# A change to a kernel

A Trainium2 kernel in raw Bass. Each change is traced through the code before it is run; then its result is given, and at the end why.

## The inputs

From the reference program:

~~~python
D_MODEL = 1024
BATCH = 1
SEQ = 512
DEPTH = 2
HEAD_DIM = 64
FOX_HEADS = (3 * D_MODEL) // (8 * HEAD_DIM)
FOX_WIDTH = FOX_HEADS * HEAD_DIM
DIFF_QK_DIM = 32
DIFF_V_DIM = 2 * DIFF_QK_DIM
DIFF_HEADS = D_MODEL // (4 * DIFF_V_DIM)
DIFF_WIDTH = DIFF_HEADS * DIFF_V_DIM
SGU_HEAD_DIM = 64
SGU_WIDTH = D_MODEL - FOX_WIDTH - DIFF_WIDTH
SGU_HEADS = SGU_WIDTH // SGU_HEAD_DIM
CHUNK = 128
Q_BLOCK = 128
IN_COLS = 3 * FOX_WIDTH + FOX_HEADS + 3 * DIFF_WIDTH + 2 * SGU_WIDTH
D_FF = 2816
ALPHA = (2 * DEPTH) ** 0.25
BETA = (8 * DEPTH) ** -0.25
LN_EPS = 1e-5
NEG_INF = -1e30
kernel_name = 'hybrid_fox_diff_sgu_macaron_deepnorm'
_drawn_inputs = setup_inputs
def setup_inputs(seed: int = 0) -> dict:
    key = jax.random.key(seed)
    ks = jax.random.split(key, 32)
    L, D, F = DEPTH, D_MODEL, D_FF
    def nrm(k, shape, scale):
        return jax.random.normal(k, shape, jnp.float32) * scale
    def gain(k, shape):
        return 1.0 + nrm(k, shape, 0.02)
    return {
        'x': nrm(ks[0], (BATCH, SEQ, D), 1.0),
        'ffn_a_w_gate': nrm(ks[1], (L, D, F), D ** -0.5),
        'ffn_a_w_up': nrm(ks[2], (L, D, F), D ** -0.5),
        'ffn_a_w_down': nrm(ks[3], (L, F, D), BETA * F ** -0.5),
        'norm_a_g': gain(ks[4], (L, D)),
        'norm_a_b': nrm(ks[5], (L, D), 0.02),
        'w_in': nrm(ks[6], (L, D, IN_COLS), D ** -0.5),
        'fox_f_bias': jax.random.uniform(ks[7], (L, FOX_HEADS), jnp.float32, 1.0, 4.0),
        'diff_lambda_q1': nrm(ks[8], (L, DIFF_QK_DIM), 0.1),
        'diff_lambda_k1': nrm(ks[9], (L, DIFF_QK_DIM), 0.1),
        'diff_lambda_q2': nrm(ks[10], (L, DIFF_QK_DIM), 0.1),
        'diff_lambda_k2': nrm(ks[11], (L, DIFF_QK_DIM), 0.1),
        'diff_norm_g': gain(ks[12], (L, DIFF_WIDTH)),
        'sgu_norm_g': gain(ks[13], (L, SGU_WIDTH)),
        'sgu_norm_b': nrm(ks[14], (L, SGU_WIDTH), 0.02),
        'sgu_w_s': nrm(ks[15], (L, SGU_HEADS, CHUNK, CHUNK), CHUNK ** -0.5),
        'sgu_b_s': 1.0 + nrm(ks[16], (L, SGU_HEADS, CHUNK), 0.1),
        'w_out': nrm(ks[17], (L, D, D), BETA * D ** -0.5),
        'norm_m_g': gain(ks[18], (L, D)),
        'norm_m_b': nrm(ks[19], (L, D), 0.02),
        'ffn_b_w_gate': nrm(ks[20], (L, D, F), D ** -0.5),
        'ffn_b_w_up': nrm(ks[21], (L, D, F), D ** -0.5),
        'ffn_b_w_down': nrm(ks[22], (L, F, D), BETA * F ** -0.5),
        'norm_b_g': gain(ks[23], (L, D)),
        'norm_b_b': nrm(ks[24], (L, D), 0.02),
    }
def setup_inputs(seed=0):
    import zlib
    import numpy as np
    out = dict(_drawn_inputs(seed))
    spreads = {}
    factors = {'diff_lambda_q1': 2.923,
     'diff_lambda_k1': 7.174,
     'diff_lambda_q2': 3.924,
     'diff_lambda_k2': 3.282,
     'diff_norm_g': 22.378,
     'sgu_norm_g': 32.903,
     'sgu_norm_b': 33.629,
     'sgu_b_s': 2.892}
    for name, (base, spread) in spreads.items():
        noise = np.random.default_rng([zlib.crc32(name.encode()), seed]).standard_normal(out[name].shape)
        drawn = base * np.exp(spread * noise) if base else spread * noise
        out[name] = __import__('jax').numpy.asarray(drawn.astype(out[name].dtype))
    for name, factor in factors.items():
        out[name] = (out[name] * factor).astype(out[name].dtype)
    return out
~~~

## The kernel

This version passes the check below. Parts that the changes do not touch are left out, as marked.

~~~python
from contextlib import ExitStack
import math
import numpy as np
import concourse.bass as bass
from concourse import mybir
ALU = mybir.AluOpType
ACT = mybir.ActivationFunctionType
F32 = mybir.dt.float32
F32R = mybir.dt.float32r
AX = mybir.AxisListType
P = 128
L = 2
D = 1024
S = 512
# ... lines 15 to 17 left out
NPAIR = F // P // 2
# ... lines 19 to 40 left out
SLOT = 2 * D
# ... lines 42 to 44 left out
D_FFN, D_WO, D_FFN2, D_ALL = (int(x) for x in np.cumsum([0, NPAIR, 1, NPAIR]))
AU_FFN2, AU_ALL = A_WO, A_ALL - 1
BU_FFN2, BU_ALL = B_WO, B_ALL - 2
PLAIN = 2
SEVENS = NPAIR - PLAIN
# ... lines 50 to 77 left out
def build(nc, x_in, a_w, b_w, d_w, gb_row, gb_col, mix_row, mix_col, ws_in, lamv, out):
    ctx = ExitStack()
    with ctx:
# ... lines 81 to 87 left out
        raw = {s: sb(f"raw{s}", [P, SLOT]) for s in "ABD"}
# ... lines 89 to 145 left out
        landed = {s: sem(f"landed_{s}") for s in "ABD"}
# ... lines 147 to 176 left out
        t_ok = sem("t_ok")
        thi_ok = sem("thi_ok")
        tlo_ok = sem("tlo_ok")
# ... lines 180 to 187 left out
        m_done = sem("m_done")
# ... lines 189 to 228 left out
        rows_put = sem("rows_put")
# ... lines 230 to 283 left out
        tsum = mix[:, 0:3 * 512]
# ... lines 285 to 311 left out
        def _(sp):
            w_in_dram = {"A": a_w, "B": b_w, "D": d_w}
            def fill(s, n):
                if isinstance(n, int) and n == 0:
                    sp.dma_start(raw[s][:, :], w_in_dram[s][0, :, :]).then_inc(landed[s], 16)
                    return
                sp.wait_ge(lo_ok[s], n + AHEAD)
                sp.dma_start(raw[s][:, :], w_in_dram[s][bass.ds(n, 1), :, :].rearrange("a p n -> (a p) n")).then_inc(landed[s], 16)
# ... lines 320 to 326 left out
            def ffn(l, f):
                a0 = l * A_ALL + (A_FFN2 if f else A_FFN)
                b0 = l * B_ALL + (B_FFN2 if f else B_FFN)
                with sp.Fori(0, NPAIR - 1) as i:
                    fill("A", a0 + i + 1)
                    fill("B", b0 + i + 1)
                    fill("D", l * D_ALL + f * D_FFN2 + i + 1)
# ... lines 334 to 344 left out
            for l in range(L):
                fill("B", l * B_ALL)
                fill("D", l * D_ALL)
                if l == 0:
                    sp.wait_ge(pos_ok, 1 + DIFF_H)
                    for b in range(BODIES):
                        for h in range(2):
                            sp.dma_start(stacks[b, h, STACK - 1:STACK, 0:2, :],
                                         vals[0:1, 0:2, 0, 0:S].bitcast(F32)).then_inc(rows_put, 16)
                            if b in DIFF_AT:
                                i = 2 * DIFF_AT.index(b) + h
                                for m in range(2):
                                    sp.dma_start(stacks[b, h, STACK - 1:STACK, 2 + m, :],
                                                 brow[32 * i:32 * i + 1, :].bitcast(F32)).then_inc(rows_put, 16)
                ffn(l, 0)
                fill("B", l * B_ALL + B_NAT)
                fill("D", l * D_ALL + D_WO)
                sp.wait_ge(tlo_ok, (2 * l + 1) * SEVENS)
# ... lines 363 to 403 left out
                fill("D", l * D_ALL + D_FFN2)
# ... lines 405 to 414 left out
        def _(pool):
# ... lines 416 to 424 left out
                            pattern=[[-1, P]], channel_multiplier=1).then_inc(ident_ok, 1)
            done(g.memset(mask, 0.0))
            done(g.memset(since[:, :], 1.0))
            for h in range(DIFF_H):
                done(g.memset(slopes[:, h:h + 1], -SLOPES[h]))
            done(g.memset(half[:, :], -0.5))
            done(g.memset(alpha[:, :], ALPHA))
            done(g.memset(eps[:, :], EPS))
            done(g.memset(mone[:, :], -1.0))
            done(g.memset(vals[0:1, 0:2, 0, 0:S].bitcast(F32), -1.0))
            done(g.memset(mv[:, :, :], 0.0))
            g.memset(rstd[:, :], 1.0).then_inc(rstd_ok, NT)
            g.memset(nmr[:, :], 0.0).then_inc(nmr_ok, NT)
            for l in range(L):
                done(g.memset(olam[:, l:l + 1], 1.0 - LAM_INIT[l]))
                done(g.memset(ilam[:, l:l + 1], LAM_INIT[l]))
            for p in range(BODIES):
                done(g.memset(qscale[:, p:p + 1], (HD // 2) ** -0.5 if p in DIFF_AT else HD ** -0.5))
            pool.wait_ge(const_ok, n)
            done(g.affine_select(out=mask, in_=mask, compare_op=ALU.is_ge, fill=NEG, base=0,
                                 pattern=[[-1, P]], channel_multiplier=1))
            done(g.affine_select(out=since[:, :], in_=since[:, :], compare_op=ALU.is_ge, fill=0.0, base=-3 * P,
                                 pattern=[[1, 7 * P]], channel_multiplier=-1))
            pool.wait_ge(const_ok, n)
            g.iota(pos, pattern=[[1, S]], base=0, channel_multiplier=0,
                   allow_small_or_imprecise_dtypes=True).then_inc(pos_ok, 1)
            assert n == CONSTS
            pool.wait_ge(pos_ok, 1)
            for h in range(DIFF_H):
                pool.wait_ge(pos_ok, 1 + h)
                g.tensor_tensor(brow[32 * h:32 * h + 1, :], pos, slopes[64:65, h:h + 1].broadcast_to([1, S]),
                                ALU.mult).then_inc(pos_ok, 1)
            pool.wait_ge(pos_ok, 1 + DIFF_H)
            def wait_here():
                g.tensor_tensor(idle[:, 1:2], eps[:, :], eps[:, :], ALU.add)
            def scale_gain(q):
                pool.wait_ge(gbr_landed, 16 * q + 16)
                for w in range(2):
                    g.tensor_tensor(gbr[:, w, :], gbr[:, w, :], alpha[:, :].broadcast_to([P, D]), ALU.mult).then_inc(rs_step, 1)
            def residual(l, j):
                q = 3 * l + j
                s0 = q * 7
                pool.wait_ge(rs_step, s0 + 2)
                pool.wait_ge(za_ok, 3 * q + 3)
                pool.wait_ge(zd_ok, q + 1)
                pool.wait_ge(x_ok, (q + 1) * 2 * NC)
                def gain(t):
                    g.tensor_tensor(res[:, t, :], nat[:, t, :], gbr[:, 0, :], ALU.mult).then_inc(rs_step, 1)
                def bias(t, k):
                    pool.wait_ge(rs_step, s0 + 2 + k)
                    g.tensor_tensor(res[:, t, :], res[:, t, :], gbr[:, 1, :], ALU.add).then_inc(res_ok, 1)
                def rest():
                    for t in range(NT):
                        bias(t, t + 1)
                    g.memset(idle[:, 2:3], 0.0).then_inc(rs_step, 1)
                if j == 1:
                    for t in range(NT):
                        gain(t)
                    return rest
                for h in (0, 2):
                    gain(h)
                    gain(h + 1)
                    bias(h, h + 1)
                    bias(h + 1, h + 2)
                g.memset(idle[:, 2:3], 0.0).then_inc(rs_step, 1)
            def root(v, out_, in_, step, k, ready, n_):
# ... lines 491 to 496 stand in the diff
                    pool.wait_ge(mv_ok, NT * q + t + 1)
                    g.tensor_tensor(ve[:, t:t + 1], mv[:, t, 1:2], eps[:, :], ALU.add).then_inc(ve_ok, 1)
                    g.tensor_tensor(nmr0[:, t:t + 1], mv[:, t, 0:1], mone[:, :], ALU.mult).then_inc(nmr_step, 1)
                    pool.wait_ge(ve_ok, NT * q + t + 1)
                    g.tensor_tensor(rstd[:, t:t + 1], ve[:, t:t + 1], half[:, 0:1], ALU.pow).then_inc(rstd_ok, 1)
                    pool.wait_ge(nmr_step, NT * q + t + 1)
                    pool.wait_ge(rstd_ok, NT * q + t + 5)
                    g.tensor_tensor(nmr[:, t:t + 1], nmr0[:, t:t + 1], rstd[:, t:t + 1], ALU.mult).then_inc(nmr_ok, 1)
            pool.wait_ge(x_landed, 16)
            wait_here()
            for l in range(L):
                if l == 0:
# ... lines 509 to 514 stand in the diff
                pool.wait_ge(ws_landed, 16 * l + 16)
                wait_here()
                g.affine_select(out=wsr, in_=wsr, compare_op=ALU.is_ge, fill=0.0, base=0,
                                pattern=[[0, SGU_H], [1, P]], channel_multiplier=-1).then_inc(ws_tri, 1)
                pool.wait_ge(gmv_ok, NT * l + NT)
                root(gve[:, :], grs[:, :], gmv[:, :, 1], gve_ok, l + 1, grs_ok, NT)
                residual_rest()
                def half_lo(s, h, ready, n, lo_done):
                    pool.wait_ge(ready, n)
                    c = slice(h * D, h * D + D)
                    g.tensor_tensor(wlo[s][:, c], raw[s][:, c], whi[s][:, c].bitcast(F32), ALU.subtract).then_inc(lo_done, 1)
                def query_half(b):
                    half_lo("A", 0, qw_hi_ok, l * BODIES + b, qw_ok)
                def key_half(b):
                    half_lo("A", 1, hi_ok["A"], l * A_ALL + A_QK + b + 1, lo_ok["A"])
                def load_stack(b, h):
                    n = l * BODIES + b + 1
                    pool.wait_ge(q_put, 16 * 12 * n)
                    pool.wait_ge(k_put, 16 * 12 * n)
                    if b:
                        G = (b - 1) * STEPS + (h + 1) * NT - 1
                        pool.wait_ge(s_done[1 if is_diff(G) else 0], count(l, G, 1 if is_diff(G) else 0))
                    else:
                        pool.wait_ge(y_done, (l * Y_ALL + Y_WO) * 8 + AHEAD)
                    for lo, hi in ((STACK - 1, STACK), (0, STACK - 1)):
                        g.dma_start(stack[h][lo:hi, :, :], stacks[b, h, lo:hi, :, :]).then_inc(stacked[h], 16)
                def norm_root(p):
                    c = slice(p * STEPS, p * STEPS + STEPS)
                    pool.wait_ge(dms_ok, l * DIFF_P + p + 1)
                    root(dve_[:, c], drs[:, c], dms[:, c], dve_ok, l * DIFF_P + p + 1, drs_ok, STEPS)
                pool.wait_ge(rows_put, 16 * 18)
                pool.wait_ge(c_put, 16 * 2 * FOX_H * (l + 1))
                load_stack(0, 0)
                load_stack(0, 1)
                query_half(1)
                key_half(1)
                query_half(2)
                key_half(2)
                for h, lo_done in enumerate((None, lo_ok["B"])):
                    pool.wait_ge(hi_ok["B"], l * B_ALL + B_WO + 1)
                    c = slice(h * D, h * D + D)
                    ins = g.tensor_tensor(wlo["B"][:, c], raw["B"][:, c], whi["B"][:, c].bitcast(F32), ALU.subtract)
                    if lo_done:
                        ins.then_inc(lo_done, 1)
                for b in range(EARLY_BODY):
                    if b - 1 in DIFF_AT:
                        norm_root(DIFF_AT.index(b - 1))
                    load_stack(b + 1, 0)
                    query_half(b + 3)
                    load_stack(b + 1, 1)
                    key_half(b + 3)
                load_stack(BODIES - 1, 0)
                load_stack(BODIES - 1, 1)
                norm_root(DIFF_P - 1)
                pool.wait_ge(s_done[0], count(l, ALL - 1, 0))
                half_lo("D", 0, hi_ok["D"], l * D_ALL + D_WO + 1, dw_ok)
                half_lo("D", 1, hi_ok["D"], l * D_ALL + D_WO + 1, lo_ok["D"])
                half_lo("B", 0, hi_ok["B"], l * B_ALL + B_WO + 2, bw_ok)
                half_lo("B", 1, hi_ok["B"], l * B_ALL + B_WO + 2, lo_ok["B"])
                pool.wait_ge(hi_ok["A"], l * A_ALL + A_FFN2 + 1)
                g.tensor_tensor(wlo["A"][:, :], raw["A"][:, :], whi["A"][:, :].bitcast(F32),
                                ALU.subtract).then_inc(lo_ok["A"], 1)
# ... lines 577 to 582 stand in the diff
            pool.wait_ge(gbr_landed, 16 * 3 * L + 16)
            pool.wait_ge(za_ok, 3 * 3 * L + 1)
            g.tensor_tensor(nat[:, 0, :], nat[:, 0, :], gbr[:, 0, :], ALU.mult).then_inc(fin_pool, 1)
            pool.wait_ge(fin_pool, 1)
            g.tensor_tensor(nat[:, 0, :], nat[:, 0, :], gbr[:, 1, :], ALU.add).then_inc(fin_pool, 1)
        @block.scalar
        def _(act):
            a = nc.scalar
            def split(s, n):
                act.wait_ge(landed[s], n * 16 + 16)
                a.activation(whi[s][:, :], raw[s][:, :], ACT.Copy).then_inc(hi_ok[s], 1)
            def split_half(n, h, step):
                if h == 0:
                    act.wait_ge(landed["A"], n * 16 + 16)
                t = slice(h * D, h * D + D)
                a.activation(whi["A"][:, t], raw["A"][:, t], ACT.Copy).then_inc(step, 1)
            def turn_z(q, b_fill, y):
                act.wait_ge(gbc_landed, 16 * q + 16)
                for h in range(2):
                    for c in range(NC):
                        act.wait_ge(turned, q * NC + h * NT + c // 2 + 1)
                        if h == 1:
                            act.wait_ge(x_ok, q * 2 * NC + c + 1)
                        b = bank[HALF_BANKS[h][c // 2]]
                        a.activation(x32[c], b[:, (c % 2) * HALF:(c % 2) * HALF + HALF], ACT.Identity, bias=gbc[:, 1, c:c + 1],
                                     scale=gbc[:, 0, c:c + 1]).then_inc(x32_ok, 1)
                    if h == 0:
                        act.wait_ge(x2_landed, 16)
                        normalise(q, (2,))
                        act.wait_ge(y_done, y * 8 + AHEAD)
                        split("B", b_fill)
            def normalise(q, tiles):
                for t in tiles:
                    act.wait_ge(nmr_ok, NT * q + t + 1)
                    a.activation(nat[:, t, :], res[:, t, :], ACT.Identity, bias=nmr[:, t:t + 1],
                                 scale=rstd[:, t:t + 1]).then_inc(za_ok, 1)
            def ffn(l, f):
                turn_z(3 * l + 2 * f, l * B_ALL + f * B_FFN2, l * Y_ALL + f * Y_FFN2)
                def pair(i, last):
                    it = l * 2 * NPAIR + f * NPAIR + i
                    n = (2 * l + f) * PLAIN + last
                    if last:
                        act.wait_ge(m_done, (2 * l + f + 1) * SEVENS * 7)
                    else:
                        act.wait_ge(y_done, (l * Y_ALL + f * Y_FFN2) * 8 + AHEAD)
                    split("D", l * D_ALL + f * D_FFN2 + i)
                    act.wait_ge(used["A"], l * AU_ALL + f * AU_FFN2 + i + 1)
                    a.activation(silu["A"], bank[0][:, :], ACT.Silu).then_inc(silu_ok["A"], 1)
                    split("A", l * A_ALL + f * A_FFN2 + i + 1)
                    act.wait_ge(h32_ok["A"], it + 1 + AHEAD)
                    a.activation(hhi["A"], h32["A"], ACT.Copy).then_inc(hhi_ok["A"], 1)
                    act.wait_ge(used["B"], l * BU_ALL + f * BU_FFN2 + i + 1)
                    for h in range(2):
                        a.activation(silu["B"][:, h * 256:h * 256 + 256], bank[2][:, h * 256:h * 256 + 256],
                                     ACT.Silu).then_inc(silu_ok["B"], 1)
                    for h in range(2):
                        act.wait_ge(h32_ok["B"], it * 2 + h + 1 + AHEAD)
                        a.activation(hhi["B"][:, h * 256:h * 256 + 256], h32["B"][:, h * 256:h * 256 + 256],
                                     ACT.Copy).then_inc(hhi_ok["B"], 1)
                    if not last:
                        split("B", l * B_ALL + f * B_FFN2 + i + 1)
                def seven(j):
                    i = j + 1
                    it = l * 2 * NPAIR + f * NPAIR + i
                    n = (2 * l + f) * SEVENS + j
                    act.wait_ge(used["A"], l * AU_ALL + f * AU_FFN2 + i + 1)
                    a.activation(silu["A"], bank[0][:, :], ACT.Silu).then_inc(silu_ok["A"], 1)
                    split("A", l * A_ALL + f * A_FFN2 + i + 1)
                    act.wait_ge(h32_ok["A"], it + 1 + AHEAD)
# ... lines 652 to 660 stand in the diff
                        a.activation(silu["B"][:, h * HALF:h * HALF + HALF], bank[2][:, h * HALF:h * HALF + HALF],
                                     ACT.Silu).then_inc(silu_ok["B"], 1)
                    act.wait_ge(h32_ok["B"], it * 2 + 2 + AHEAD)
                    a.activation(hi7[:, A_AT["A12"]:A_AT["A22"] + 1, :],
                                 h32["B"].rearrange("p (a n) -> p a n", a=2), ACT.Copy).then_inc(a2_hi, 1)
                    act.wait_ge(s12_ok, 2 * n + 2)
                    a.activation(hi7[:, A_AT["S1"]:A_AT["S2"] + 1, :],
                                 sums[:, S_AT["S1"]:S_AT["S2"] + 1, :], ACT.Copy).then_inc(s12_hi, 1)
                    act.wait_ge(s4_ok, n + 1)
                    a.activation(hi7[:, A_AT["S4"], :], sums[:, S_AT["S4"], :], ACT.Copy).then_inc(s4_hi, 1)
                    split("B", l * B_ALL + f * B_FFN2 + i + 1)
                pair(0, False)
                with act.Fori(0, SEVENS) as j:
                    seven(j)
                pair(NPAIR - 1, True)
                normalise(3 * l + 2 * f + 1, (0, 1))
            act.wait_ge(lam_step, 2)
            a.activation(lame[:, :, :], lams[:, :, :], ACT.Exp).then_inc(lame_ok, 1)
            split("A", 0)
            for l in range(L):
                ffn(l, 0)
                turn_z(3 * l + 1, l * B_ALL + B_NAT, l * Y_ALL + Y_WO)
                def query(b):
                    act.wait_ge(q_done, l * BODIES + b + 1)
                    if b:
                        act.wait_ge(q_put, 16 * 12 * (l * BODIES + b))
                    a.activation(stage(b)[0], bank[6][:, :], ACT.Copy, scale=qscale[:, b:b + 1]).then_inc(qhi_ok, 1)
                def key(b):
                    act.wait_ge(used["A"], l * AU_ALL + A_QKS[b] + 1)
                    if b:
                        act.wait_ge(k_put, 16 * 12 * (l * BODIES + b))
                    a.activation(stage(b)[2], bank[7][:, :], ACT.Copy).then_inc(khi_ok, 1)
                def query_half(b):
                    if b > 1:
                        act.wait_ge(q_done, l * BODIES + b)
                    split_half(l * A_ALL + A_QK + b, 0, qw_hi_ok)
                def key_half(b):
                    if b > 1:
                        act.wait_ge(used["A"], l * AU_ALL + A_QK + b)
                    split_half(l * A_ALL + A_QK + b, 1, hi_ok["A"])
                act.wait_ge(used["A"], l * AU_ALL + A_NATS[0] + 1)
                split("A", l * A_ALL + A_QKS[0])
                for j in range(NPROJ):
                    lo, at, n_ = V_PARTS[j]
                    if j == NPROJ - 1:
                        act.wait_ge(used["A"], l * AU_ALL + A_NATS[j] + 1)
                        query_half(1)
                        key_half(1)
                    act.wait_ge(used["B"], l * BU_ALL + B_NAT + j + 1)
                    if j < NPROJ - 1:
                        split("B", l * B_ALL + B_NAT + j + 1)
                    act.wait_ge(used["A"], l * AU_ALL + A_NATS[j] + 1)
                    if j == 1:
                        split("A", l * A_ALL + A_NATS[2])
                    if j == 0:
                        act.wait_ge(rows_put, 16 * 18)
                        act.wait_ge(rs_step, (3 * l + 1) * 7 + 2 + NT)
                    for t in range(NT):
                        src = bank[t + NAT_BANK[j]]
                        if j == 0:
                            a.activation(nat[:, t, 0:SGU_W], src[:, 0:SGU_W], ACT.Gelu_apprx_tanh).then_inc(gate_ok, 1)
                        elif j == 1:
                            a.activation(nat[:, t, Y_SGU:Y_SGU + SGU_W], src[:, 0:SGU_W], ACT.Gelu_apprx_tanh)
                        a.activation(vhi[:, t, at:at + n_], src[:, lo:lo + n_], ACT.Copy).then_inc(vhi_ok, 1)
                    if j == 0:
                        act.wait_ge(ws_tri, l + 1)
# ... lines 727 to 759 left out
                def wo_half(s, n, h):
                    act.wait_ge(landed[s], n * 16 + 16)
                    c = slice(h * D, h * D + D)
                    ins = a.activation(whi[s][:, c], raw[s][:, c], ACT.Copy)
# ... lines 764 to 773 left out
                for G in range(ALL):
# ... lines 775 to 787 left out
                    if b == BODIES - 1:
                        if k in LATE_TURNS:
                            y_hi(LATE_TURNS[k])
                        if k in (NT, NT + 1):
                            act.wait_ge(s_done[0], count(l, ALL - STEPS + NT - 1, 0))
                            wo_half("D", l * D_ALL + D_WO, k - NT)
# ... lines 794 to 803 left out
        def _(pe):
# ... lines 805 to 868 left out
            def down(l, f, i, only=range(8)):
                n = (2 * l + f) * PLAIN + (i > 0)
                if only[0] == 0 and i:
                    pe.wait_ge(m_free, (2 * l + f + 1) * SEVENS * 7 + AHEAD)
                pe.wait_ge(lo_ok["D"], l * D_ALL + f * D_FFN2 + i + 1 + AHEAD)
# ... lines 874 to 878 left out
            def seventh(n, d, k):
# ... lines 880 to 883 left out
                if k == 1:
                    pe.wait_ge(tlo_ok, n + 1)
# ... lines 886 to 900 left out
                ins.then_inc(m_done, 1)
# ... lines 902 to 916 left out
            def late_weights(l, n):
                pe.wait_ge(yt_ok, l * NC + len(EARLY) + n + 1)
                ready, at = [(dw_ok, l + 1), (lo_ok["D"], l * D_ALL + D_WO + 1 + AHEAD),
# ... lines 920 to 928 left out
            def ffn(l, f):
# ... lines 930 to 955 left out
                with pe.Fori(0, SEVENS) as j:
                    gate_up("B", j + 1)
                    gate_up("A", j + 2, between=lambda k: seventh((2 * l + f) * SEVENS + j,
                                                                  l * D_ALL + f * D_FFN2 + j + 1, k))
# ... lines 960 to 1172 left out
        def _(dve):
# ... lines 1174 to 1176 left out
            def split(s, n):
                dve.wait_ge(hi_ok[s], n + 1)
                v.tensor_tensor(wlo[s][:, :], raw[s][:, :], f32(whi[s][:, :]), ALU.subtract).then_inc(lo_ok[s], 1)
            def half_chunk(q, h, c):
# ... lines 1181 to 1185 left out
                if c >= 1:
                    dve.wait_ge(xhi_ok, n)
                    v.tensor_tensor(xlo[:, c - 1, t], x32[c - 1], f32(xhi[:, c - 1, t]), ALU.subtract).then_inc(x_ok, 1)
            def turn(q, b_fill, begun):
                for h in range(2):
                    for c in range(begun if h == 0 else 0, NC + 1):
                        half_chunk(q, h, c)
                        if h == 0 and c == (5 if begun else 4):
# ... lines 1194 to 1196 left out
                            v.tensor_scalar(nat[:, last, :], res[:, last, :], mv[:, last, 0:1], rstd[:, last:last + 1],
                                            ALU.subtract, ALU.mult).then_inc(zd_ok, 1)
# ... lines 1199 to 1202 left out
                r = res[:, t, hf * 512:hf * 512 + 512]
                v.scalar_tensor_tensor(out=r, in0=bank[b][:, :], scalar=scale, in1=r,
                                       op0=ALU.mult, op1=ALU.add).then_inc(step, 1)
            def add(y, o, scale):
                dve.wait_ge(y_done, y * 8 + o + 1 + AHEAD)
                accumulate(o, (LATE_BANK[o] if y % Y_ALL == Y_WO else 4 + o % 4) if isinstance(y, int) else 4 + o % 4, scale, y_free)
            def add_outputs(y, scale, tiles):
                dve.wait_ge(y_free, y * 8 + 4)
                for o in range(8):
                    if o % 2 == 0:
                        dve.wait_ge(res_ok, tiles + o // 2 + 1)
                    add(y, o, scale)
            def last_outputs(l, j, y, scale):
                q = 3 * l + j
                dve.wait_ge(y_free, y * 8 + 4)
                def stats(o):
                    t, hf = divmod(o, 2)
                    dve.wait_ge(y_free, y * 8 + 4 + o + 1)
                    v.bn_stats(st[:, t, hf, :], res[:, t, hf * 512:hf * 512 + 512]).then_inc(st_ok, 1)
                    if hf == 1:
                        dve.wait_ge(st_ok, q * 8 + o + 1)
                        wait_here(6 + t)
                        v.bn_aggr(mv[:, t, :], st[:, t, :, :].rearrange("p a n -> p (a n)")).then_inc(mv_ok, 1)
                for o in range(4):
                    add(y, o, scale)
                    if o >= 1:
                        stats(o - 1)
                stats(3)
                ends = (l, j) == (L - 1, 2)
                late = 8 if ends else 8 - HELD
                for o in range(4, late):
                    add(y, o, scale)
                    if o >= 5:
                        stats(o - 1)
                if not ends:
                    stats(late - 1)
                    half_chunk(q + 1, 0, 0)
                    half_chunk(q + 1, 0, 1)
                    for o in range(late, 8):
                        add(y, o, scale)
                        half_chunk(q + 1, 0, 2 + o - late)
                    for c in range(2 + HELD, 4):
                        half_chunk(q + 1, 0, c)
                    for o in range(late, 8):
                        stats(o)
                else:
                    stats(7)
            def ffn(l, f):
                turn(3 * l + 2 * f, l * B_ALL + f * B_FFN2, 4 if l + f else 0)
                def pair(i):
                    it = l * 2 * NPAIR + f * NPAIR + i
                    n = (2 * l + f) * PLAIN + (i > 0)
                    split("D", l * D_ALL + f * D_FFN2 + i)
                    dve.wait_ge(silu_ok["A"], it + 1)
                    v.tensor_tensor(h32["A"], silu["A"], bank[1][:, :], ALU.mult).then_inc(h32_ok["A"], 1)
                    split("A", l * A_ALL + f * A_FFN2 + i + 1)
                    dve.wait_ge(hhi_ok["A"], n + 1 + AHEAD)
                    v.tensor_tensor(hlo["A"], h32["A"], f32(hhi["A"]), ALU.subtract).then_inc(h_ok["A"], 1)
                    if i:
                        fold(4)
                    for h in range(2):
                        t = slice(h * 256, h * 256 + 256)
                        dve.wait_ge(silu_ok["B"], it * 2 + h + 1)
                        v.tensor_tensor(h32["B"][:, t], silu["B"][:, t], bank[3][:, t], ALU.mult).then_inc(h32_ok["B"], 1)
                    for h in range(2):
# ... lines 1268 to 1285 stand in the diff
                    to = res[:, t:t + 2, c:c + 512] if k >= 4 else sum_q[k]
                    v.scalar_tensor_tensor(out=to, in0=psum[:, 4 + k % 2 * 2:6 + k % 2 * 2, :], scalar=0.5 * sign, in1=to,
                                           op0=ALU.mult, op1=ALU.add).then_inc(m_free, 1)
                def fold(k):
                    q = 2 * l + f
                    c11, c21 = res[:, 0:2, 0:512], res[:, 2:4, 0:512]
                    c12, c22 = res[:, 0:2, 512:1024], res[:, 2:4, 512:1024]
                    m1, m5, m6, m7 = sum_q[0], sum_q[2], sum_q[3], sum_q[1]
                    def add_to(y, x, after=None):
                        if after is not None:
                            dve.wait_ge(fold_ok, q * 8 + after)
                        v.tensor_tensor(y, y, x, ALU.add).then_inc(fold_ok, 1)
                    if k == 0:
                        dve.wait_ge(m_free, (q + 1) * SEVENS * 7 - 3 + AHEAD)
                        add_to(m6, m1)
                    elif k == 1:
                        add_to(m7, m6, 1)
                    elif k == 2:
                        add_to(m6, m5)
                    elif k == 3:
                        dve.wait_ge(m_free, (q + 1) * SEVENS * 7 - 1 + AHEAD)
                        add_to(c21, m7, 2)
                    else:
                        add_to(m7, m5)
                        dve.wait_ge(m_free, (q + 1) * SEVENS * 7 + AHEAD)
                        add_to(c12, m6, 3)
                        add_to(c22, m7, 5)
                        add_to(c11, m1)
                def seven(j, more=True):
                    i = j + 1
                    it = l * 2 * NPAIR + f * NPAIR + i
                    n = (2 * l + f) * SEVENS + j
                    d = l * D_ALL + f * D_FFN2 + i
                    a11, a21, a12, a22 = (h32[s][:, h * HALF:h * HALF + HALF] for s in "AB" for h in range(2))
                    s1, s2, s3, s4 = (sums[:, S_AT[k], :] for k in ("S1", "S2", "S3", "S4"))
                    def low(k, raw_, n_=1):
                        c = slice(A_AT[k], A_AT[k] + n_)
                        return v.tensor_tensor(lo7[:, c, :], raw_, f32(hi7[:, c, :]), ALU.subtract)
                    dve.wait_ge(silu_ok["A"], it + 1)
                    v.tensor_tensor(h32["A"], silu["A"], bank[1][:, :], ALU.mult).then_inc(h32_ok["A"], 1)
                    dve.wait_ge(h32_ok["A"], it + 1 + AHEAD)
                    v.tensor_tensor(s3, a11, a21, ALU.subtract).then_inc(s3_ok, 1)
                    split("A", l * A_ALL + f * A_FFN2 + i + 1)
                    dve.wait_ge(a1_hi, 2 * n + 2)
                    low("A11", a11.rearrange("p (a n) -> p a n", a=1))
                    low("S3", sums[:, S_AT["S3"]:S_AT["S3"] + 1, :]).then_inc(a1_lo, 1)
                    split("D", d)
                    dve.wait_ge(thi_ok, n + 1)
                    v.tensor_tensor(tlo, tsum, f32(thi), ALU.subtract).then_inc(tlo_ok, 1)
                    for h in range(2):
                        t = slice(h * HALF, h * HALF + HALF)
                        dve.wait_ge(silu_ok["B"], it * 2 + h + 1)
                        v.tensor_tensor(h32["B"][:, t], silu["B"][:, t], bank[3][:, t], ALU.mult).then_inc(h32_ok["B"], 1)
                    dve.wait_ge(h32_ok["B"], it * 2 + 2 + AHEAD)
                    v.tensor_tensor(s1, a21, a22, ALU.add).then_inc(s12_ok, 1)
                    dve.wait_ge(s12_ok, 2 * n + 1)
                    v.tensor_tensor(s2, s1, a11, ALU.subtract).then_inc(s12_ok, 1)
                    dve.wait_ge(s12_ok, 2 * n + 2)
                    v.tensor_tensor(s4, a12, s2, ALU.subtract).then_inc(s4_ok, 1)
                    dve.wait_ge(s12_hi, n + 1)
                    low("S1", sums[:, S_AT["S1"]:S_AT["S2"] + 1, :], 2).then_inc(s12_lo, 1)
                    gather(n, 0)
                    dve.wait_ge(a2_hi, n + 1)
                    low("A12", h32["B"].rearrange("p (a n) -> p a n", a=2), 2).then_inc(a2_lo, 1)
# ... lines 1350 to 1360 stand in the diff
                        if not more:
                            fold(k - 4)
                        gather(n, k)
                    if not more:
                        fold(3)
# ... lines 1366 to 1375 stand in the diff
                seven(SEVENS - 1, False)
                pair(NPAIR - 1)
                last_outputs(l, 2 * f, l * Y_ALL + f * Y_FFN2 + 1, 0.5)
            def wait_here(i):
                v.memset(idle[0:1, i:i + 1], 0.0)
            for b in range(4):
                v.memset(free[0:1, b:b + 1], 0.0).then_inc(y_free, 1)
            for b in range(2):
                v.memset(free[0:1, 4 + b:5 + b], 0.0).then_inc(za_ok, 1)
            counted_ahead = [y_ok, lo_ok["A"], lo_ok["B"], lo_ok["D"], y_done, h32_ok["A"], h32_ok["B"], hhi_ok["A"],
                             hhi_ok["B"], nat_free["A"], nat_free["B"], pv_done, o_ok, m_free]
            for b, counted in enumerate(counted_ahead):
                v.memset(ahead[0:1, b:b + 1], 0.0).then_inc(counted, AHEAD)
            dve.wait_ge(lam_landed, 16)
            v.tensor_tensor(lamp[:, :, :, 0, :], lamp[:, :, :, 0, :], lamp[:, :, :, 1, :], ALU.mult).then_inc(lam_step, 1)
            dve.wait_ge(lam_step, 1)
            v.tensor_reduce(lams[:, :, :], lamp[:, :, :, 0, :], AX.X, ALU.add).then_inc(lam_step, 1)
            dve.wait_ge(lame_ok, 1)
            v.tensor_tensor(nlam[:, :], lame[:, :, 1], lame[:, :, 0], ALU.subtract).then_inc(lam_step, 1)
            dve.wait_ge(lam_step, 3)
            dve.wait_ge(const_ok, CONSTS)
            v.tensor_tensor(nlam[:, :], nlam[:, :], ilam[:, :], ALU.subtract).then_inc(lam_step, 1)
            split("A", 0)
            v.tensor_copy(maskr[:, :], mask)
            v.tensor_copy(identr[:, :], ident[:, :])
            dve.wait_ge(pos_ok, 1 + DIFF_H)
            dve.wait_ge(lam_step, 4)
            for l in range(L):
                ffn(l, 0)
                turn(3 * l + 1, l * B_ALL + B_NAT, 4)
                dve.wait_ge(mix_landed, l * 32 + 32)
                v.tensor_copy(nlam1[:, :], nlam[:, bass.ds(l, 1)]).then_inc(nlam1_ok, 1)
                v.tensor_scalar(diff_g, diff_g, olam[:, bass.ds(l, 1)], None, ALU.mult).then_inc(dgs_ok, 1)
                split("A", l * A_ALL + A_QKS[0])
                split("B", l * B_ALL + B_NAT + 1)
                def query(b):
                    dve.wait_ge(qhi_ok, l * BODIES + b + 1)
                    v.scalar_tensor_tensor(out=stage(b)[1], in0=bank[6][:, :], scalar=qscale[:, b:b + 1],
                                           in1=f32(stage(b)[0]), op0=ALU.mult, op1=ALU.subtract).then_inc(qk_ok, 1)
                def key(b):
                    dve.wait_ge(khi_ok, l * BODIES + b + 1)
                    v.tensor_tensor(stage(b)[3], bank[7][:, :], f32(stage(b)[2]), ALU.subtract).then_inc(qk_ok, 1)
                def values(j):
                    lo, at, n_ = V_PARTS[j]
                    for t in range(NT):
                        src = bank[t + NAT_BANK[j]]
                        dve.wait_ge(vhi_ok, l * 3 * NT + j * NT + t + 1)
                        if j == 0:
                            v.tensor_tensor(flog[:, t, :], src[:, F_AT:F_AT + FOX_H], f_bias, ALU.add).then_inc(f_ok, 1)
                        v.tensor_tensor(vlo[:, t, at:at + n_], src[:, lo:lo + n_], f32(vhi[:, t, at:at + n_]),
                                        ALU.subtract).then_inc(nat_free["AAB"[j]], 1)
                values(0)
                dve.wait_ge(f_ok, l * NT + NT)
                v.scalar_tensor_tensor(out=fneg[:, :, :], in0=flog[:, :, :], scalar=-1.0, in1=flog[:, :, :],
                                       op0=ALU.mult, op1=ALU.min).then_inc(fneg_ok, 1)
                dve.wait_ge(gate_ok, l * NT + NT)
                for t in range(NT):
                    v.bn_stats(gst[:, t, :], nat[:, t, 0:SGU_W]).then_inc(gst_ok, 1)
                query(0)
                dve.wait_ge(gst_ok, l * NT + NT)
                wait_here(4)
                for t in range(NT):
                    v.bn_aggr(gmv[:, t, :], gst[:, t, :]).then_inc(gmv_ok, 1)
                dve.wait_ge(wshi_ok, l + 1)
                v.tensor_tensor(wslo, wsr, f32(wshi), ALU.subtract).then_inc(wslo_ok, 1)
                split("A", l * A_ALL + A_NATS[1])
                key(0)
                dve.wait_ge(fln_ok, l + 1)
                v.scalar_tensor_tensor(out=lf[:, :, :], in0=flog[:, :, :], scalar=0.0, in1=fln[:, :, :],
                                       op0=ALU.min, op1=ALU.subtract).then_inc(lf_ok, 1)
                dve.wait_ge(grs_ok, l + 1)
                for t in range(NT):
                    v.tensor_scalar(nat[:, t, 0:SGU_W], nat[:, t, 0:SGU_W], gmv[:, t, 0:1], grs[:, t:t + 1],
                                    ALU.subtract, ALU.mult).then_inc(gn_ok, 1)
# ... lines 1450 to 1456 left out
                v.tensor_tensor(glo, nat[:, :, 0:SGU_W], f32(ghi), ALU.subtract).then_inc(glo_ok, 1)
                dve.wait_ge(chi_ok, l + 1)
                v.tensor_tensor(brow[32:32 + FOX_H, :], bank[4][0:FOX_H, :], f32(brow[0:FOX_H, :]),
                                ALU.subtract).then_inc(c_ok, 1)
# ... lines 1461 to 1471 left out
                def y_lo(i):
# ... lines 1473 to 1475 left out
                    v.tensor_tensor(xlo[:, c, :], bank[b][:, :], f32(xhi[:, c, :]), ALU.subtract).then_inc(yt_ok, 1)
# ... lines 1477 to 1529 left out
                def p_lo(G):
                    w_ = (G % NT + 1) * P
                    dve.wait_ge(pthi_ok, l * ALL + G + 1)
                    v.tensor_tensor(ptlo[G % 2][:, 0:w_], bank[4 + G % 2][:, 0:w_], f32(pthi[G % 2][:, 0:w_]),
                                    ALU.subtract).then_inc(pt_ok, 1)
# ... lines 1535 to 1585 left out
            for n, t in enumerate((1, 2, 3)):
# ... lines 1587 to 1589 left out
                v.scalar_tensor_tensor(out=nat[:, t, :], in0=res[:, t, :], scalar=mv[:, t, 0:1], in1=gbr[:, 0, :],
                                       op0=ALU.subtract, op1=ALU.mult).then_inc(fin_step, 1)
# ... lines 1592 to 1654 left out
~~~

## The check

Each version is built for the chip and then run in the instruction-level simulator with its race detector on. The run must end, and the outputs must be finite and agree with the reference within bounds. A version can fail by a data race, a semaphore race, a deadlock, NaN or inf, wrong values, a read of memory that it has not written, or a refusal by the build. The simulator fills memory that was never written with NaN and refuses most reads of bytes that still belong to an earlier tile. The race detector takes semaphore waits and drains, with what follows from them, as order. Queue order serves between TensorE's matmuls and transposes, except in the row-tile case below; on another engine it does not order a compute instruction's write after an earlier compute instruction's read, whatever the distance. It also counts as data races, when nothing orders them, two engines on one PSUM bank and 32-partition quadrant, reads included; two matmuls from different row tiles of one tiling mode into one bank and quadrant; and two Pool instructions in which different Q7 cores both read or both write the same 16 partitions, the cores being counted from each operand's start partition. A wait on an engine's compute instruction covers its earlier compute instructions. Most reads of SBUF or PSUM bytes last written under another tensor's name are refused, padding included.

## Change 1, to the kernel above

~~~diff
--- before.py
+++ after.py
@@ -491,6 +491,23 @@
                 g.tensor_tensor(v, in_, eps[:, :].broadcast_to([P, n_]), ALU.add).then_inc(step, 1)
                 pool.wait_ge(step, k)
                 g.tensor_tensor(out_, v, half[:, 0:n_], ALU.pow).then_inc(ready, 1)
+            def weight_sums(n, d):
+                b12, b11, b21, b22 = (raw["D"][:, i * 512:i * 512 + 512] for i in range(4))
+                t2, t3, t4 = (tsum[:, i * 512:i * 512 + 512] for i in range(3))
+                pool.wait_ge(landed["D"], d * 16 + 16)
+                g.tensor_tensor(t3, b22, b12, ALU.subtract).then_inc(t_ok, 1)
+                g.tensor_tensor(b12, b12, b11, ALU.subtract).then_inc(t_ok, 1)
+                pool.wait_ge(t_ok, 4 * n + 2)
+                g.tensor_tensor(t2, b22, b12, ALU.subtract).then_inc(t_ok, 1)
+                pool.wait_ge(t_ok, 4 * n + 3)
+                g.tensor_tensor(t4, t2, b21, ALU.subtract).then_inc(t_ok, 1)
+            def all_weight_sums(l, f):
+                n, d = (2 * l + f) * SEVENS, l * D_ALL + f * D_FFN2 + 1
+                weight_sums(n, d)
+                with pool.Fori(1, SEVENS) as j:
+                    pool.wait_ge(tlo_ok, n + j)
+                    pool.wait_ge(m_done, (n + j) * 7 - 4)
+                    weight_sums(n + j, d + j)
             def norm(l, j):
                 q = 3 * l + j
                 for t in range(NT):
@@ -509,6 +526,7 @@
                     scale_gain(0)
                 residual(l, 0)
                 g.memset(nat[:, :, :], 0.0).then_inc(q_zero, 1)
+                all_weight_sums(l, 0)
                 scale_gain(3 * l + 1)
                 norm(l, 0)
                 residual_rest = residual(l, 1)
@@ -577,6 +595,7 @@
                 norm(l, 1)
                 residual(l, 2)
                 g.memset(nat[:, :, :], 0.0).then_inc(q_zero, 1)
+                all_weight_sums(l, 1)
                 if l < L - 1:
                     scale_gain(3 * l + 3)
                 norm(l, 2)
@@ -652,9 +671,8 @@
                     a.activation(hi7[:, A_AT["A11"], :], h32["A"][:, 0:HALF], ACT.Copy).then_inc(a1_hi, 1)
                     act.wait_ge(s3_ok, n + 1)
                     a.activation(hi7[:, A_AT["S3"], :], sums[:, S_AT["S3"], :], ACT.Copy).then_inc(a1_hi, 1)
-                    act.wait_ge(t_ok, 4 * n + 2)
+                    act.wait_ge(t_ok, 4 * n + 4)
                     split("D", l * D_ALL + f * D_FFN2 + i)
-                    act.wait_ge(t_ok, 4 * n + 4)
                     a.activation(thi, tsum, ACT.Copy).then_inc(thi_ok, 1)
                     act.wait_ge(used["B"], l * BU_ALL + f * BU_FFN2 + i + 1)
                     for h in range(2):
@@ -1268,18 +1286,6 @@
                         t = slice(h * 256, h * 256 + 256)
                         dve.wait_ge(hhi_ok["B"], n * 2 + h + 1 + AHEAD)
                         v.tensor_tensor(hlo["B"][:, t], h32["B"][:, t], f32(hhi["B"][:, t]), ALU.subtract).then_inc(h_ok["B"], 1)
-                def weight_sums(n, d, k):
-                    b12, b11, b21, b22 = (raw["D"][:, i * 512:i * 512 + 512] for i in range(4))
-                    t2, t3, t4 = (tsum[:, i * 512:i * 512 + 512] for i in range(3))
-                    if k == 0:
-                        dve.wait_ge(landed["D"], d * 16 + 16)
-                        v.tensor_tensor(t3, b22, b12, ALU.subtract).then_inc(t_ok, 1)
-                        v.tensor_tensor(b12, b12, b11, ALU.subtract).then_inc(t_ok, 1)
-                    else:
-                        dve.wait_ge(t_ok, 4 * n + 2)
-                        v.tensor_tensor(t2, b22, b12, ALU.subtract).then_inc(t_ok, 1)
-                        dve.wait_ge(t_ok, 4 * n + 3)
-                        v.tensor_tensor(t4, t2, b21, ALU.subtract).then_inc(t_ok, 1)
                 def gather(n, k):
                     dve.wait_ge(m_done, n * 7 + k + 1)
                     t, c, sign = {4: (0, 0, 1), 5: (2, 0, -1), 6: (0, 512, 1)}.get(k, (0, 0, 1))
@@ -1350,11 +1356,7 @@
                     dve.wait_ge(s4_hi, n + 1)
                     low("S4", sums[:, S_AT["S4"]:S_AT["S4"] + 1, :]).then_inc(s4_lo, 1)
                     gather(n, 1)
-                    if more:
-                        weight_sums(n + 1, d + 1, 0)
                     gather(n, 2)
-                    if more:
-                        weight_sums(n + 1, d + 1, 1)
                     gather(n, 3)
                     split("B", l * B_ALL + f * B_FFN2 + i + 1)
                     for k in range(4, 7):
@@ -1366,10 +1368,6 @@
                 pair(0)
                 add_outputs(l * Y_ALL + f * Y_FFN2, 0.5, NT * (3 * l + 2 * f))
                 split("B", l * B_ALL + f * B_FFN2 + 1)
-                if (l, f) == (0, 0):
-                    dve.wait_ge(rows_put, 16 * 18)
-                for k in range(2):
-                    weight_sums((2 * l + f) * SEVENS, l * D_ALL + f * D_FFN2 + 1, k)
                 dve.wait_ge(q_zero, 2 * l + f + 1)
                 with dve.Fori(0, SEVENS - 1) as j:
                     seven(j)
~~~

### Trace

1. The diff in order.
 - Pool gains `weight_sums(n, d)`. It reads and writes `raw["D"]`, writes `tsum` (a view of `mix`), waits on `landed["D"]`, and raises `t_ok`.
 - Pool gains `all_weight_sums(l, f)`: one call, then a `Fori(1, SEVENS)` with waits on `tlo_ok` and `m_done`.
 - Pool calls it for f=0 after the first `q_zero` memset, and for f=1 after the second.
 - ACT's wait before `split("D", ...)` rises from `4 * n + 2` to `4 * n + 4`.
 - DVE loses its `weight_sums`, the two `if more:` calls in `seven`, and the preparation in `ffn`. That preparation holds `dve.wait_ge(rows_put, 16 * 18)` for (0, 0).

2. Counts. F is 2816, so NPAIR = 11 and SEVENS = 9. For l=0, f=0, n=0 and d=1. The first call waits for `landed["D"]` at 32 and raises `t_ok` to 4. Trip j=1 has n=1, d=2, `tlo_ok` at 1 and `m_done` at 3, and takes `t_ok` to 8. Trip j=4 has d=5, `landed` at 96, `tlo_ok` at 4, `m_done` at 24, and ends with `t_ok` at 20. Trip j=8 has d=9, `landed` at 160, `tlo_ok` at 8, `m_done` at 52, and ends at 36. The second FFN starts at n=9. ACT's `4 * n + 4` asks 4, 8, ... 36, which matches. Pool alone raises `t_ok`, so the counts stay aligned.

3. Is `tsum` overwritten while still read? Its readers outside Pool are ACT's `a.activation(thi, tsum, ...)` and DVE's `v.tensor_tensor(tlo, tsum, f32(thi), ...)`. DVE issues the latter after `thi_ok`, so `tlo_ok` at n+j covers both readers of the previous trip. Closed for trips 1 to 8. For f=1, the first call has no `tlo_ok` wait. It follows `norm` and `residual(l, 2)`, which wait on statistics that DVE produces after the first FFN. The `tlo` instructions precede those on DVE, so the readers are covered.

4. Is `raw["D"]` safe? SP refills it only after `lo_ok["D"]` at `n + AHEAD`, meaning the previous DVE split has finished. Pool waits for that fill to land. ACT copies `raw` only after all four sums, and DVE subtracts after `hi_ok["D"]`. The raised ACT threshold also covers `t4`, which reads `b21` and `t2`. The old first threshold would have covered `t3` and the in-place write alone, so the merge is stricter.

5. Inside `weight_sums`, `t3` reads `b12` and the next instruction overwrites `b12` with no wait between them. The Trainium skill says consecutive Pool instructions are no barrier between Q7 cores, but each core serves its own 16 partitions. Here every operand starts at partition 0, so no core touches another core's share. Yet the check does not accept queue order as ordering a write after an earlier read outside TensorE. The removed DVE pair had the same shape and passed, so this shape alone is not a sure failure; it remains a possible one. The dependent reads do wait: `4 * n + 2` before `t2` and `4 * n + 3` before `t4`.

6. Operand legality: Pool performs fp32 `tensor_tensor` with `ALU.subtract` on SBUF only, as `half_lo` does. No PSUM operand occurs. Pool waits on `landed["D"]` with a register value, as DVE did.

7. Does Pool now block something needed inside the FFN? `scale_gain(3 * l + 1)` and `norm(l, 0)` come later, and `norm` serves the end of the FFN. `res_ok` for `add_outputs` comes from `residual(l, 0)`, issued before, and so is the memset that raises `q_zero`. Trip j=8 needs `tlo_ok` at 8 and `m_done` at 52, that is, three products of the eighth group. Those depend on sums already made. No cycle appears.

8. The removed `rows_put` wait. SP issues reads of `vals[0:1, 0:2, 0, 0:S]` and `brow[32 * i:32 * i + 1, :]`, each with `.then_inc(rows_put, 16)`, 18 in all. DVE waited for all 288 before its first `weight_sums` and thus before `seven(0)`. The wait's place says that scratch first written from there on shares bytes with those sources. Which buffer shares them (`tsum`, `sums`, `hi7`, `lo7`, `thi` or `tlo`) is declared in lines left out.

9. Does another edge replace it? After its constants, the Pool path to the first `weight_sums` waits on `x_landed`, `gbr_landed`, `rs_step`, `za_ok`, `zd_ok`, `x_ok` and `landed["D"]` at 32. Pool's own `rows_put` wait stands far later, before `load_stack(0, 0)`. ACT's stands at `j == 0` of the value projections, after the whole FFN. DVE has no other printed one.

10. Does `landed["D"]` at 32 imply the rows? SP issues that fill after the row DMAs, on the same queue. The Trainium skill's DMA page states that completion is not FIFO per issuing engine, and that only the full count shows that all data has landed. The row DMAs also have different shapes from the fill. The old DVE code waited on this same `landed` count and still had `rows_put`, so the fill does not stand in for it.

11. Following the paths after the change: Pool writes `tsum` after `landed["D"]` alone. DVE's `seven(0)` writes `sums` after `silu_ok["A"]`, and ACT writes `hi7` after `s3_ok`. Formerly ACT inherited the row order through DVE's `s3_ok` and `t_ok`. Now neither chain contains `rows_put`. Whichever of these views overlays `vals` or `brow`, its first write is unordered against a DMA read of the row. The detector reports missing order even when the DMA has long finished.

12. Weighing. Counts, refills, thresholds and progress all hold. The remaining fault is the lost guard between the row DMAs' reads and the first scratch writes of the first FFN, with the same-engine write after read on Pool as a lesser one. The overlay itself is not printed, so certainty is limited, but the guard had no other visible use at that place. A data race is forecast, at the first FFN of layer 0.

Verdict before the run: it fails with a data race (chance of passing: 27 in 100).

### Result

The version passed the check. It also gave the right result on a Trainium2 chip.

## Why change 1 passed

A near version failed with a data race:

~~~text
RaceCondition: Single-core race (core 0)
WRITE(rawD) without proper synchronization with prior op READ(rawD) which is Pool instruction #53, but this WRITE is only synchronized with Pool instructions through #52. The current op is SDMA packets on HWDGE queue of SP (qSPDynamicHW) engines 0,1,2,3,4,5,6,7,8,9,10,11,12,13,14,15 (#31 on engine 0).
Prior Instruction I-694 :  PL TensorTensor wait:S[t_ok]>=2 out=[dt.float32@mix_set:[[1542, 128], [1, 512]]] in=[dt.float32@rawD_set+1536:[[2048, 128], [1, 512]], dt.float32@rawD_set:[[2048, 128], [1, 512]]] op=AluOpType.subtract  update:S[t_ok]++1
[cut]
~~~

From that version to this one:

~~~diff
--- before.py
+++ after.py
@@ -672,7 +672,6 @@
                     act.wait_ge(s3_ok, n + 1)
                     a.activation(hi7[:, A_AT["S3"], :], sums[:, S_AT["S3"], :], ACT.Copy).then_inc(a1_hi, 1)
-                    act.wait_ge(t_ok, 4 * n + 2)
+                    act.wait_ge(t_ok, 4 * n + 4)
                     split("D", l * D_ALL + f * D_FFN2 + i)
-                    act.wait_ge(t_ok, 4 * n + 4)
                     a.activation(thi, tsum, ACT.Copy).then_inc(thi_ok, 1)
                     act.wait_ge(used["B"], l * BU_ALL + f * BU_FFN2 + i + 1)
~~~

The easiest break is the refill of `raw["D"]`. SP's `fill` waits only on `lo_ok["D"]`, which DVE's `split("D", d)` raises after ACT's copy. In the passing kernel before the change DVE made the sums itself, so its later `lo_ok["D"]` covered its earlier reads. With the sums on Pool, that chain reaches Pool only through ACT's `t_ok` wait.

`act.wait_ge(t_ok, 4 * n + 4)` before `split("D", ...)` now covers all four sums: `t4`, the last, reads `b21`, and `t2` reads `b22` and `b12`. The order is t_ok, `hi_ok["D"]`, `lo_ok["D"]`, refill.

The near version waited for `4 * n + 2` there. Its message names Pool instruction #53, with `wait:S[t_ok]>=2` and inputs at `rawD_set+1536` and `rawD_set`. That is `t2` at n=0. The SDMA write was synchronized only through #52, the in-place `b12` subtract that makes t_ok 2. The later `4 * n + 4` wait stood after the split's increment, so `lo_ok["D"]` did not inherit it. The rule comes from the message and the check: a refill DMA's write needs order, through semaphore waits or drains and what follows from them, after every earlier compute reader of those bytes.

The trace in hindsight. Step 10 went wrong: "the fill does not stand in for it". It used half of the DMA page. The non-FIFO warning there concerns a later DMA on fewer engines. The same page says each increment is a strongly ordered write, landing after that engine's earlier writes, and that HWDGE uses the lowest-numbered k engines. `fill("D", ...)` writes 128 partitions, and the message lists engines 0 to 15 for the refill. It is issued after the rows, so `landed["D"]` at 32 implies that the row DMAs have landed. Step 11 also missed that ACT's `split("A", ...)` in `pair(0, False)` waits for `landed["A"]` at 32, a fill issued after the rows too, before any `hi7` write; DVE inherits it through `hi_ok["A"]`. Which of this the checker credits, or whether any overlay exists, is not run.

Step 8 inferred an overlay from the guard's place alone. Step 11 was also inexact that ACT writes `hi7` after `s3_ok`: in `seven` the `A11` part is written after `h32_ok["A"]`, before the `s3_ok` wait. Step 12's forecast rested on steps 8, 10 and 11, and the run reported no such race. Step 5's in-place pair was not reported. Step 4 was correct and held the real answer.

To carry over. When work moves to another engine, trace each buffer refill's semaphore chain back to the moved reads' last increment. Before calling a dropped DMA wait a race, check whether a later, full-width DMA's count on the same queue already covers it.
